# A change to a kernel

A Trainium2 kernel in raw Bass. Each change is traced through the code before it is run; then its result is given, and at the end why.

## The inputs

From the reference program:

~~~python
D_MODEL = 1024
BATCH = 1
SEQ = 1024
DEPTH = 1
DEC_BATCH = 8
DEC_SEQ = 8
PAST_LEN = 512
PAGE_SIZE = 128
DIFF_HEADS = 8
DIFF_HEAD_DIM = 64
DIFF_V_DIM = 2 * DIFF_HEAD_DIM
ROT_DIM = DIFF_HEAD_DIM // 4
ROPE_THETA = 500000.0
Q_BLOCK = 128
RET_HEADS = 4
RET_KEY_DIM = 256
RET_VALUE_DIM = 512
RET_THETA = 10000.0
RET_CHUNK = 128
FFN_HIDDEN = ((8 * D_MODEL // 3 + 255) // 256) * 256
NORM_EPS = 1e-5
NEG_INF = -1e30
DIFF_QK_W = DIFF_HEADS * 2 * DIFF_HEAD_DIM
DIFF_V_W = DIFF_HEADS * DIFF_V_DIM
RET_QK_W = RET_HEADS * RET_KEY_DIM
RET_V_W = RET_HEADS * RET_VALUE_DIM
IN_WIDTHS = (DIFF_QK_W, DIFF_QK_W, DIFF_V_W, RET_QK_W, RET_QK_W, RET_V_W, RET_V_W, D_MODEL, D_MODEL)
IN_W = sum(IN_WIDTHS)
kernel_name = "hybrid_diffattn_retention_decode_step"
F32 = jnp.float32
_drawn_inputs = setup_inputs
def setup_inputs(seed: int = 0) -> dict:
    key = jax.random.key(seed)
    ks = jax.random.split(key, 24)
    n_pages = PAST_LEN // PAGE_SIZE
    n_used = DEC_BATCH * n_pages
    n_phys = n_used + n_used // 4
    page_table = jax.random.permutation(ks[0], n_phys)[:n_used].reshape(DEC_BATCH, n_pages).astype(jnp.int32)
    def nrm(k, shape, scale):
        return scale * jax.random.normal(k, shape, F32)
    return {
        "x_prompt": nrm(ks[1], (BATCH, SEQ, D_MODEL), 1.0),
        "x_sample": nrm(ks[2], (DEC_BATCH, DEC_SEQ, D_MODEL), 1.0),
        "cache_k": nrm(ks[3], (DEPTH, n_phys, PAGE_SIZE, DIFF_HEADS, 2, DIFF_HEAD_DIM), 1.0),
        "cache_v": nrm(ks[4], (DEPTH, n_phys, PAGE_SIZE, DIFF_HEADS, DIFF_V_DIM), 1.0),
        "state_ret": nrm(ks[5], (DEPTH, DEC_BATCH, RET_HEADS, RET_KEY_DIM, RET_VALUE_DIM), 0.5),
        "page_table": page_table,
        "norm_mix_g": 1.0 + nrm(ks[6], (DEPTH, D_MODEL), 0.02),
        "w_in": nrm(ks[7], (DEPTH, D_MODEL, IN_W), D_MODEL ** -0.5),
        "b_gate": nrm(ks[8], (DEPTH, 2 * D_MODEL), 0.02),
        "lambda_q1": nrm(ks[9], (DEPTH, DIFF_HEAD_DIM), 0.1),
        "lambda_k1": nrm(ks[10], (DEPTH, DIFF_HEAD_DIM), 0.1),
        "lambda_q2": nrm(ks[11], (DEPTH, DIFF_HEAD_DIM), 0.1),
        "lambda_k2": nrm(ks[12], (DEPTH, DIFF_HEAD_DIM), 0.1),
        "subln_g": 1.0 + nrm(ks[13], (DEPTH, DIFF_V_DIM), 0.02),
        "w_pa": nrm(ks[14], (DEPTH, DIFF_V_W, D_MODEL), DIFF_V_W ** -0.5),
        "w_pb": nrm(ks[15], (DEPTH, RET_V_W, D_MODEL), RET_V_W ** -0.5),
        "w_o": nrm(ks[16], (DEPTH, D_MODEL, D_MODEL), D_MODEL ** -0.5),
        "norm_ffn_g": 1.0 + nrm(ks[17], (DEPTH, D_MODEL), 0.02),
        "w_gu": nrm(ks[18], (DEPTH, D_MODEL, 2 * FFN_HIDDEN), D_MODEL ** -0.5),
        "w_down": nrm(ks[19], (DEPTH, FFN_HIDDEN, D_MODEL), FFN_HIDDEN ** -0.5),
        "norm_final_g": 1.0 + nrm(ks[20], (D_MODEL,), 0.02),
    }
def setup_inputs(seed=0):
    import zlib
    import numpy as np
    out = dict(_drawn_inputs(seed))
    spreads = {}
    factors = {'b_gate': 8.0,
     'lambda_q1': 8.0,
     'lambda_k1': 8.0,
     'subln_g': 6.538,
     'norm_ffn_g': 4.284,
     'norm_final_g': 2.957}
    for name, (base, spread) in spreads.items():
        noise = np.random.default_rng([zlib.crc32(name.encode()), seed]).standard_normal(out[name].shape)
        drawn = base * np.exp(spread * noise) if base else spread * noise
        out[name] = __import__('jax').numpy.asarray(drawn.astype(out[name].dtype))
    for name, factor in factors.items():
        out[name] = (out[name] * factor).astype(out[name].dtype)
    return out
~~~

## The kernel

This version passes the check below. Parts that the changes do not touch are left out, as marked.

~~~python
import math
from contextlib import ExitStack
import numpy as np
import concourse.bass as bass
from concourse import mybir
F = mybir.dt.float32
R = mybir.dt.float32r
I32 = mybir.dt.int32
BF = mybir.dt.bfloat16
ALU = mybir.AluOpType
ACT = mybir.ActivationFunctionType
AX = mybir.AxisListType
D = 1024
TP = 1024
DB, DS = 8, 8
TS = DB * DS
T = TP + TS
# ... lines 18 to 24 left out
RH, RK, RV = 4, 256, 512
CH = 128
NC = TP // CH
# ... lines 28 to 38 left out
QA, KA, VA, QR, KR, VR = 0, 1024, 2048, 3072, 4096, 5120
PW = N_TM * WN
# ... lines 41 to 100 left out
        self.i, self.per, self.at = i, per, self.n
# ... lines 102 to 112 left out
def hybrid_layer(nc, x_prompt, x_sample, cache_k, cache_v, state_ret, page_table, norm_mix_g, w_in, b_gate,
# ... lines 114 to 120 left out
    proj = nc.dram_tensor("proj", [T, PW], F).ap()
# ... lines 122 to 172 left out
    psum = ctx.enter_context(nc.psum_tensor("psum", [128, 8, 512], F))
# ... lines 174 to 198 left out
    def w_source(w):
# ... lines 200 to 203 left out
        if w < W_O:
            half, n = divmod(w - W_PB, 2)
# ... lines 206 to 208 left out
        chunk, n = divmod(w - W_DN, 2)
        k0 = sum(DOWN_K[:chunk])
        return w_down[0].rearrange("(k p) n -> p k n", p=128)[:, k0:k0 + DOWN_K[chunk], n * WN:(n + 1) * WN]
    def load_half(sp, src, h, nk=KD):
# ... lines 213 to 344 left out
        p, (full, free, bank) = rows(t), norm_banks[tag]
# ... lines 346 to 432 left out
    def sp_project(sp):
# ... lines 434 to 453 left out
        def store(i, j, t, n_roped, n_raw):
# ... lines 455 to 460 left out
            sp.dma_start(proj[t * 128:t * 128 + rows(t), bass.ds(col, WN)],
# ... lines 462 to 699 left out
    def att_rows(half, col):
        h, c = divmod(half, 2)
        return proj[c * HALF:(c + 1) * HALF, col + h * 128:col + (h + 1) * 128].rearrange("(b p) d -> p b d", p=128)
# ... lines 703 to 711 left out
    def sp_vr_attention(sp):
        def store_unit(u):
# ... lines 714 to 718 left out
            sp.dma_start(proj[t * 128:t * 128 + rows(t), VR + j * WN:VR + (j + 1) * WN],
                         edge[0:rows(t), u % 3 * WN:(u % 3 + 1) * WN]).then_inc(stored[u % 3], 16)
        def store_half(half):
            h, c = divmod(half, 2)
            sp.wait_ge(a_ready, half + 1)
            sp.dma_start(a_t[h * 128:(h + 1) * 128, c * HALF:(c + 1) * HALF], a_out[half % 2]).then_inc(a_stored[half % 2], 16)
        def copy_rows(n):
# ... lines 726 to 731 left out
            sp.dma_start(out, proj[t * 128:t * 128 + rows(t), col:col + D]).then_inc(copied, 16)
# ... lines 733 to 737 left out
        for n in range(STEPS):
            h, j = divmod(n, NQ)
# ... lines 740 to 791 left out
    def pe_vr_attention(pe):
# ... lines 793 to 796 left out
        def scores(n):
            h, qb = divmod(n, NQ)
# ... lines 799 to 824 left out
        def values(n):
            h, qb = divmod(n, NQ)
# ... lines 827 to 1039 left out
    s_prob = acc1[:, 5632:5632 + PAST + DS]
# ... lines 1041 to 1048 left out
    v_own = gain[0:DS, 0:D]
# ... lines 1050 to 1076 left out
    class Beside:
# ... lines 1078 to 1080 left out
        def to(self, kg):
            while self.at is not None and self.at < kg:
                self.at = next(self.steps, None)
# ... lines 1084 to 1127 left out
    def sp_load_decode(sp):
        for s in range(3):
            sp.wait_ge(stored[s], 16 * (1 + 4 * NT // 3))
        for x, col in ((q_new, QA), (k_new, KA)):
            sp.dma_start(x, proj[TP:T, col:col + D]).then_inc(new_loaded, 16)
# ... lines 1133 to 1138 left out
    def sp_kr_decode(sp):
        def store_unit(u):
            w, t = W_KR + u // NT, u % NT
            sp.wait_ge(roped, 4 * NT + 2 + u + 1)
            sp.dma_start(proj[t * 128:t * 128 + rows(t), w * WN:(w + 1) * WN],
                         edge[0:rows(t), u % 3 * WN:(u % 3 + 1) * WN]).then_inc(stored[u % 3], 16)
        def load_own(s):
            sp.dma_start(v_own, proj[TP + DS * s:TP + DS * (s + 1), VA:VA + D]).then_inc(vo_loaded, 16)
# ... lines 1147 to 1157 left out
        beside = Beside(unit_steps())
        numbers = first_pages
        for s in range(DB):
# ... lines 1161 to 1168 left out
            for p in range(NPG):
                beside.to(at + 5 * p + 2)
# ... lines 1171 to 1174 left out
            beside.to(at + 29)
        beside.to(at + 30)
# ... lines 1177 to 1181 left out
        beside.to(math.inf)
        sp.wait_ge(s_out_t_full, DB)
        sp_load_v(sp, 1)
    def pe_kr_decode(pe):
# ... lines 1186 to 1210 left out
        def scores_new(s):
            for e in range(2):
                for j in range(4):
                    last = nc.tensor.matmul(psum[32 * j:32 * j + 32, SN, 0:DS], queries(4 * e + j),
                                            k_new_t[:, 4 * e + j, s * DS:(s + 1) * DS], start=e == 0, stop=e == 1)
            last.then_inc(s_full, 1)
        def weights(s):
            pe.wait_ge(s_comb_ready, s + 1)
            pe.wait_ge(s_mix_ready, s)
            for b in range(NPG + 1):
                m = 128 if b < NPG else DS
# ... lines 1222 to 1224 left out
        def outputs(s):
# ... lines 1226 to 1228 left out
            for p in range(NPG + 1):
                if p < NPG:
                    pe.wait_ge(pg_loaded[p], 16 * (2 * s + 2))
                for j in range(4):
# ... lines 1233 to 1236 left out
                    else:
                        last = nc.tensor.matmul(out, s_mix_t[0:DS, NPG, 16 * j:16 * j + 16], v_own[:, cols],
# ... lines 1239 to 1270 left out
    def act_kr_decode(act):
# ... lines 1272 to 1282 left out
        beside = Beside(unit_steps())
        for s in range(DB):
            at = dec_kg(s)
            for p in range(NPG):
                beside.to(at + 5 * p)
                page(s, p)
            beside.to(at + 22)
            act.wait_ge(s_max, s + 1)
            act.wait_ge(s_mix_full, s)
            nc.scalar.activation(s_prob, psum[:, ST:ST + 2, :].rearrange("p b n -> p (b n)")[:, 0:PAST + DS],
                                 ACT.Exp, bias=neg_max[0][:, 0:1], accum_out=sums[0][:, 0:1]).then_inc(s_exp, 1)
            beside.to(at + 25)
# ... lines 1295 to 1297 left out
            nc.scalar.copy(s_mix_t[0:DS, NPG, :], psum[0:DS, BM, NPG * TS:(NPG + 1) * TS]).then_inc(s_mix_ready, 1)
            beside.to(at + 29)
# ... lines 1300 to 1302 left out
        beside.to(math.inf)
    def dve_kr_decode(dve):
# ... lines 1305 to 1341 left out
        def widen(s):
            dve.wait_ge(s_full, s)
            for c in range(2):
                r = slice(c * DHD, (c + 1) * DHD)
                wide = q_wide[r, :].rearrange("p (e y) -> p e y", y=144)[:, :, 0:128].rearrange("p e (j x) -> p e j x", x=32)
                last = nc.vector.tensor_scalar(
                    wide[:, :, :, c * DS:(c + 1) * DS],
                    q_new_t[r, :, s * DS:(s + 1) * DS].rearrange("p (e j) t -> p e j t", j=4), DHD ** -0.5, None, ALU.mult)
            last.then_inc(wide_ready, 1)
        beside = Beside(unit_steps())
        widen(0)
        for s in range(DB):
            at = dec_kg(s)
            beside.to(at + 20)
            flat = psum[:, ST:ST + 2, :].rearrange("p b n -> p (b n)")
            dve.wait_ge(s_full, s + 1)
            dstep.done(nc.vector.tensor_tensor(flat[:, PAST:PAST + DS], flat[:, PAST:PAST + DS], comb[:, TS + 2:TS + 2 + DS],
                                               ALU.add))
            dstep.wait(dve)
            nc.vector.tensor_reduce(neg_max[0][:, 0:1], flat[:, 0:PAST + DS], AX.X, ALU.max, negate=True).then_inc(s_max, 1)
# ... lines 1362 to 1368 left out
            beside.to(at + 32)
            dve.wait_ge(s_out_t_full, s + 1)
            for e in range(2):
                last = nc.vector.tensor_scalar(
                    o_new.rearrange("p (j e) t -> p e j t", e=2)[:, e, :, s * DS:(s + 1) * DS],
                    psum[:, BQ, e * 136:e * 136 + 128].rearrange("p (j x) -> p j x", x=32)[:, :, 0:DS], 1.0, None,
# ... lines 1375 to 1380 left out
        beside.to(math.inf)
# ... lines 1382 to 1390 left out
    KT = RK // 128
    VT = RV // 128
    CHB = RH * NC
    BT, BO, BU, BR, BG, BN, BA = 0, 1, 2, 3, 4, 6, 7
# ... lines 1395 to 1397 left out
    assert LAG + BEAT * CHB == 24 * ROWS
# ... lines 1399 to 1405 left out
    n_state = [fm_view(128, KT, RV) for _ in range(4)]
    state = fm_view(128, KT, RV)
    r_rows = fm_view(128, RV)
    qk_t = fm_view(128, 2 * KT, 128)
    rv_in_at = fm_at[0]
    rv_in = fm_view(128, RV)
    own_v = fm_view(128, RV)
    rq_in, rk_in = fm_view(128, RK), fm_view(128, RK)
    nr_rows = fm_view(128, RV)
    nv_in = nr_rows[0:TS, :]
    rv_at = fm_at[0]
    fm_view(128, RV)
# ... lines 1418 to 1420 left out
    nqk_t = gain[:, 768:1024].rearrange("p (k n) -> p k n", n=TS)
# ... lines 1422 to 1430 left out
    rv_high, rv_low = (tail_r[:, KD * 128 + a:KD * 128 + a + RV] for a in (rv_at, rv_in_at))
    q_own = xs_flat[:, 256:512].rearrange("p (k b r) -> p k b r", k=KT, r=16)
    k_dec_high, k_dec_low = (tail_r[:, 512 + RK * s:512 + RK * (s + 1)] for s in range(2))
    SG0 = 2 * T
    own_k = edge[:, 2944:3200]
    n_decay = edge[0:TS, 3200:3200 + TS]
    r_sq = [o_square_sum[s][:, 0:1] for s in range(2)]
    nr_var = sums[0][:, 0:1]
    root_v, root_y, root_z, root_seed = (x[:, 0:1] for x in (o_var, o_rstd, o_newton, o_seed))
    rc_loaded = sem("rc_loaded")
    rv_loaded = sem("rv_loaded")
    own_k_loaded = sem("own_k_loaded")
    own_v_loaded = sem("own_v_loaded")
    gate_mul = sem("gate_mul")
    rd_loaded = [sem("rd_loaded0"), sem("rd_loaded1")]
    rg_loaded = sem("rg_loaded")
    rg_stored = sem("rg_stored")
    rt_full = sem("rt_full")
    rt_read = sem("rt_read")
    kv_split = sem("kv_split")
    qk_full = sem("qk_full")
    pt_ready = sem("pt_ready")
    upd_full = sem("upd_full")
    state_ready = sem("state_ready")
    ro_full = sem("ro_full")
    rsq_ready = sem("rsq_ready")
    rvar_ready = sem("rvar_ready")
    rnorm_ready = sem("rnorm_ready")
    rr_full = sem("rr_full")
    r_ready = sem("r_ready")
    state_stored = sem("state_stored")
    n_loaded = sem("n_loaded")
    ng_loaded = sem("ng_loaded")
    n_stored = sem("n_stored")
    ns_loaded = [sem(f"ns_loaded{s}") for s in range(4)]
    ns_stored = [sem(f"ns_stored{s}") for s in range(4)]
    nt_full = sem("nt_full")
    nt_read = sem("nt_read")
    nq_ready = sem("nq_ready")
    nqk_full = sem("nqk_full")
    np_ready = sem("np_ready")
    own_ready = sem("own_ready")
    nu_full = sem("nu_full")
    ns_ready = sem("ns_ready")
    nr_full = sem("nr_full")
    nr_read = sem("nr_read")
    nn_ready = sem("nn_ready")
    nrr_full = sem("nrr_full")
    n_ready = sem("n_ready")
    def gate_bank(q):
        return {3 * ROWS - 2: BA, 3 * ROWS - 1: BG}.get(q, BG + q % 2)
    def row_bank(c):
        return BN if c == CHB - 1 else BR
    def gate_holder(q):
        return max(v for v in range(3 * ROWS - 3) if gate_bank(v) == gate_bank(q))
    def chunk_kg(c):
        return LAG + BEAT * c
    QUAD_BANKS = (BO, BR, BN, BA)
    QUAD_AT = {}
    for g in range(2 * RH):
        mark = 24 * (4 * g + 1) + 14
        at = mark if g == 0 else chunk_kg(-(-(mark - 11 - LAG) // BEAT)) + 11
        QUAD_AT[at], QUAD_AT[at + 6] = 2 * g, 2 * g + 1
    STORE_AT = {at + 8 + 2 * j: (n // 2, j) for at, n in QUAD_AT.items() if n % 2 for j in range(4)}
    RELOAD_AT = {at + 9: (g + 1, j) for at, (g, j) in STORE_AT.items()}
    HIGH_AT = [3, 6, 15, 16, 18, 20, 22]
    LOW_AT = [5, 8, 17, 18, 20, 22, 23]
    LOAD_AT = {11: 3, 13: 4, 20: 5, 22: 6, 23: 7}
    def state_rows(x, i, b):
        return x[0, b, i, :, :].rearrange("(k p) e -> p k e", p=128)
    def gate_rows(x, i, n):
        return x[i * RV:(i + 1) * RV, n * 128:(n + 1) * 128].rearrange("(b e) n -> e b n", e=128)
    def sample_rows(x, i):
        return x[i * RV:(i + 1) * RV, TP:T].rearrange("(b e) n -> e b n", e=128)
    def sp_load_qk_inputs(sp, i):
        sp.wait_ge(ns_ready, 2 * DB * i)
        for x, col in ((nq_in, QR), (nk_in, KR)):
            sp.dma_start(x, proj[TP:T, i * RK + col:(i + 1) * RK + col]).then_inc(n_loaded, 16)
    def sp_load_inputs(sp, i):
        sp.dma_start(n_decay, c_ret_new[i]).then_inc(n_loaded, 16)
        sp.dma_start(n_qdec, c_ret_qdec[i]).then_inc(n_loaded, 16)
    def sp_load_own_rows(sp, i):
        sp.wait_ge(nrr_full, i)
        sp.dma_start(nv_in, proj[TP:T, i * RV + VR:(i + 1) * RV + VR]).then_inc(n_loaded, 16)
    def sp_gates(sp):
        def wait_gates(i):
            for s in range(2):
                sp.wait_ge(gate_stored[s], 16 * (1 + 2 * (i + 1)))
        def load_state(g, j):
            if g >= 1:
                sp.wait_ge(ns_stored[j], 16 * g)
            if g < 2 * RH:
                sp.dma_start(n_state[j], state_rows(state_ret, g // 2, g % 2 * 4 + j)).then_inc(ns_loaded[j], 16)
        def store_state(g, j):
            sp.wait_ge(ns_ready, 8 * g + 4 + j + 1)
            sp.dma_start(state_rows(ret_sample, g // 2, g % 2 * 4 + j), n_state[j]).then_inc(ns_stored[j], 16)
        def store_gate(row):
            s = row % 2
            sp.wait_ge(gate_ready, row + 1)
            sp.dma_start(gates[row * 128:(row + 1) * 128, :], edge[:, s * T:(s + 1) * T]).then_inc(gate_stored[s], 16)
        def load_decay(i):
            if i >= 2:
                sp.wait_ge(rnorm_ready, NC * (i - 1))
                sp.wait_ge(state_ready, 2 * NC * (i - 1))
                sp.wait_ge(ns_ready, 2 * DB * (i - 1))
            sp.dma_start(decay[i % 2], c_ret[i]).then_inc(rd_loaded[i % 2], 16)
        def load_chunk(c):
            if c >= 1:
                sp.wait_ge(rt_full, c)
                sp.wait_ge(kv_split, 4 * c - 2)
# ... lines 1541 to 1550 stand in the diff
        def load_own_keys(g):
            if g == 0:
                sp.wait_ge(bank_full, G_FM)
            sp.wait_ge(own_ready, g + 1)
            sp.wait_ge(nu_full, 8 * g)
            for j in range(4):
                sp.dma_start(own_k[32 * j:32 * j + DS, :], own_rows(g, j, RK, KR)).then_inc(own_k_loaded, 16)
        def load_own_values(g):
            sp.wait_ge(nu_full, 8 * g)
            for j in range(4):
                sp.dma_start(own_v[32 * j:32 * j + DS, :], own_rows(g, j, RV, VR)).then_inc(own_v_loaded, 16)
        def store_rows(c):
            sp.wait_ge(r_ready, c + 1)
            sp.dma_start(gate_rows(r_t, c // NC, c % NC), r_gate).then_inc(rg_stored, 16)
        def load_gate(c):
            sp.wait_ge(rg_stored, 16 * c)
            if c % NC == 0:
                wait_gates(c // NC)
            sp.dma_start(r_gate, gate_rows(gates, c // NC, c % NC)).then_inc(rg_loaded, 16)
        def gate_steps():
            for row in range(ROWS):
                g, r = divmod(row, 4)
                i = row // 8
                for x in range(24):
                    yield 24 * row + x
                    if x == 5 and row:
                        store_gate(row - 1)
                    if x == 16 and r == 1:
                        load_w(sp, W_FM + row // 4 + 2)
                    if (row, x) == (0, 9):
                        load_own_keys(0)
                    if 24 * row + x in STORE_AT:
                        store_state(*STORE_AT[24 * row + x])
                    if 24 * row + x in RELOAD_AT:
                        load_state(*RELOAD_AT[24 * row + x])
                    if (r, x) == (3, 1) and g + 1 < 2 * RH:
                        load_own_keys(g + 1)
                        load_own_values(g + 1)
                    if row % 8 == 5 and x == 9:
                        sp.wait_ge(n_stored, 16 * i)
                        wait_gates(i)
                        sp.dma_start(nr_gate, sample_rows(gates, i)).then_inc(ng_loaded, 16)
                    if row % 8 == 7 and x == 3 and i + 1 < RH:
                        sp_load_qk_inputs(sp, i + 1)
                        sp_load_inputs(sp, i + 1)
                    if row % 8 == 7 and x == 9 and i + 1 < RH:
                        sp_load_own_rows(sp, i + 1)
                    if row % 8 == 7 and x == 11:
                        sp.wait_ge(n_ready, i + 1)
                        sp.dma_start(sample_rows(r_t, i), nr_gate).then_inc(n_stored, 16)
                    if (row, x) == (ROWS - 2, 23):
                        sp.wait_ge(s_a_stored, 16)
                        for j in range(3):
                            sp.wait_ge(ns_stored[j], 16 * 2 * RH)
                        sp_refill(sp, 0, 0)
                        sp_refill(sp, 0, 1)
                    if (row, x) == (ROWS - 1, 9):
                        sp.wait_ge(ns_stored[3], 16 * 2 * RH)
                        sp_refill(sp, 0, 2)
                    if row == ROWS - 1 and x in LOAD_AT:
                        sp_refill(sp, 0, LOAD_AT[x])
            yield 24 * ROWS + 5
            sp.wait_ge(upd_full, 2 * CHB)
            sp.dma_start(edge[:, SG:SG + T], gates[G_A:G_A + 128, :]).then_inc(sg_loaded, 16)
            store_gate(ROWS - 1)
        for s in range(2):
            sp.sem_inc(gate_stored[s], 16)
        sp.wait_ge(a_ready, 2 * DH)
        for j in range(4):
            load_state(0, j)
# ... lines 1621 to 1627 stand in the diff
        beside = Beside(gate_steps())
        beside.to(LAG + 2)
        load_chunk(1)
        for c in range(CHB):
            at = chunk_kg(c)
# ... lines 1633 to 1641 stand in the diff
            if c % NC == NC - 1:
                sp.wait_ge(state_ready, 2 * c + 2)
                sp.dma_start(ret_prompt[0, 0, c // NC, :, :].rearrange("(k p) e -> p k e", p=128), state).then_inc(
                    state_stored, 16)
            beside.to(at + 16)
            if c + 2 < CHB:
                load_chunk(c + 2)
            if c % NC == 2 and 2 <= c // NC + 1 < RH:
                load_decay(c // NC + 1)
        beside.to(math.inf)
        store_rows(CHB - 1)
        sp.wait_ge(rg_stored, 16 * CHB)
        sp.wait_ge(state_stored, 16 * RH)
        sp.wait_ge(n_stored, 16 * RH)
        for s in range(2):
            sp.wait_ge(gate_stored[s], 16 * (1 + ROWS // 2))
    def pe_gates(pe):
        issued = {"inner": 0, "rows": 0, "quads": 0}
        def sample_piece(row, x):
            g, r = divmod(row, 4)
            i, m = divmod(row, 8)
            if (m, x) == (0, 12):
                pe.wait_ge(n_loaded, 80 * (i + 1) if i else 32)
                pe.wait_ge(n_ready, i)
                for src, a in ((nq_in, 0), (nk_in, KT)):
                    for b in range(KT):
# ... lines 1668 to 1675 stand in the diff
                last.then_inc(nqk_full, 1)
            if (r, x) == (1, 6):
# ... lines 1678 to 1684 stand in the diff
                for b in range(KT):
                    for j in range(4):
                        last = nc.tensor.matmul(psum[32 * j:32 * j + 16, BA, :], q_own[:, b, g % 2 * 4 + j, :],
                                                n_state[j][:, b, :], start=m == 5 and b == 0, stop=b == KT - 1)
                last.then_inc(nr_full, 1)
            if 24 * row + x in QUAD_AT:
                quad = QUAD_AT[24 * row + x]
                of, b = divmod(quad, 2)
                if b == 0:
                    pe.wait_ge(own_ready, of + 2)
                    pe.wait_ge(own_v_loaded, 64 * (of + 1))
                    pe.wait_ge(nr_read, 3 * (of // 2) + (3 if of % 2 else 1))
                pe.wait_ge(rnorm_ready, issued["inner"])
                pe.wait_ge(r_ready, issued["rows"])
                pe.wait_ge(ns_ready, 4 * quad)
                for q, bank in enumerate(QUAD_BANKS):
                    nc.tensor.matmul(psum[:, bank, :], own_k[32 * q:32 * q + DS, b * 128:(b + 1) * 128],
                                     own_v[32 * q:32 * q + DS, :], start=True, stop=True,
                                     tile_position=(32 * q, 0)).then_inc(nu_full, 1)
                issued["quads"] += 1
            if (m, x) == (7, 4):
                pe.wait_ge(nn_ready, i + 1)
                pe.wait_ge(ns_ready, 2 * DB * (i + 1))
                for v in range(VT):
                    last = nc.tensor.transpose(psum[:, BN, v * 128:(v + 1) * 128], nr_rows[:, v * 128:(v + 1) * 128],
                                               ident[:, :])
                last.then_inc(nrr_full, 1)
        def last_row():
            row = ROWS - 1
            w, m, s = W_FM + row // 4, row % 4, row // 4 % 2
            for k in range(KD):
                for c, (a, width) in enumerate(CHUNKS):
                    q = 3 * row + c
                    if k == 0 and c == 1:
                        pe.wait_ge(ns_ready, 2 * DB * RH)
                    elif k == 0:
                        pe.wait_ge(bank_free, RING + G_FM + gate_holder(q) + 1)
                    sample_piece(row, 3 * k + c)
                    for n, (wt, x) in enumerate(((w_h, xt_h1), (w_h, xt_l1), (w_l, xt_h1))):
                        last = nc.tensor.matmul(psum[:, gate_bank(q), 0:width], wt[s][:, k, m * 128:(m + 1) * 128],
                                                x[:, k, a:a + width], start=k == 0 and n == 0, stop=k == KD - 1 and n == 2)
                    if k == KD - 1:
                        last.then_inc(bank_full, 1)
                    elif c == 2:
                        last.then_inc(xt_free, 1)
                    yield
        def gate_groups():
            for q in range(3 * ROWS - 3):
                row, c = divmod(q, 3)
                w, m, s, (a, width) = W_FM + row // 4, row % 4, row // 4 % 2, CHUNKS[c]
                if q == 0:
# ... lines 1736 to 1755 left out
        def transposes(c):
            pe.wait_ge(rc_loaded, 32 * (c + 1))
            pe.wait_ge(pt_ready, c)
            for x, a in ((rq_in, 0), (rk_in, KT)):
                for k in range(KT):
# ... lines 1761 to 1763 left out
        def products(c):
            pe.wait_ge(rt_read, c + 1)
            for k in range(KT):
                last = nc.tensor.matmul(psum[:, BT, 0:128], qk_t[:, KT + k, :], qk_t[:, k, :], start=k == 0,
                                        stop=k == KT - 1)
            last.then_inc(qk_full, 1)
        def update(c, k):
# ... lines 1771 to 1774 left out
            last.then_inc(upd_full, 1)
        def inner(c):
# ... lines 1777 to 1780 left out
            for n, (weights, values) in enumerate(((p_high, rv_high), (p_low, rv_high), (p_high, rv_low))):
                last = nc.tensor.matmul(psum[:, BO, :], weights, values, start=n == 0, stop=c % NC == 0 and n == 2)
            if c % NC == 0:
                last.then_inc(ro_full, 1)
        def across(c):
            for k in range(KT):
                last = nc.tensor.matmul(psum[:, BO, :], qk_t[:, k, :], state[:, k, :], start=False, stop=k == KT - 1)
            last.then_inc(ro_full, 1)
        def rows_out(c):
# ... lines 1790 to 1793 left out
            if c == CHB - 1:
# ... lines 1795 to 1807 left out
        for c in range(CHB):
# ... lines 1809 to 1813 left out
            if c % NC:
# ... lines 1815 to 1818 left out
            if c + 1 < CHB:
                transposes(c + 1)
            gate(4)
            if c + 1 < CHB:
                products(c + 1)
            gate(7)
        rows_out(CHB - 1)
        pe.wait_ge(state_ready, 2 * CHB)
    def act_gates(act):
        def sample_piece(row, x):
            g, r = divmod(row, 4)
            i, m = divmod(row, 8)
            if (m, x) == (0, 14):
                act.wait_ge(nt_full, i + 1)
# ... lines 1833 to 1835 left out
                nc.scalar.copy(nqk_t, psum[:, BN, 0:2 * KT * TS].rearrange("p (k n) -> p k n", n=TS)).then_inc(nt_read, 1)
# ... lines 1837 to 1843 left out
                nc.scalar.copy(nr_rows, psum[:, BA, :]).then_inc(nr_read, 1)
            if (m, x) == (5, 11):
                act.wait_ge(nr_read, 3 * i + 2)
                nc.scalar.activation(psum[:, BA, :], nr_rows, ACT.Square, accum_out=nr_var).then_inc(nr_read, 1)
        def unit(q):
            row, c = divmod(q, 3)
            a, width = CHUNKS[c]
            act.wait_ge(bank_full, G_FM + q + 1)
            if row < 16:
                if c == 0:
                    act.wait_ge(gate_stored[row % 2], 16 * (row // 2 + 1))
                if q >= 2:
                    act.wait_ge(gate_mul, q - 1)
                nc.scalar.activation(edge[:, SG0 + 384 * (q % 2):SG0 + 384 * (q % 2) + width],
                                     psum[:, gate_bank(q), 0:width], ACT.Sigmoid)
                nc.scalar.copy(edge[:, row % 2 * T + a:row % 2 * T + a + width],
                               psum[:, gate_bank(q), 0:width]).then_inc(sg_ready, 1)
                act.wait_ge(sg_ready, q + 1)
                act.sem_inc(bank_free, 1)
            else:
                if c == 0:
                    act.wait_ge(gate_stored[row % 2], 16 * (row // 2 + 1))
                    if row == 16:
                        act.wait_ge(gate_mul, 48)
                        act.wait_ge(const_loaded, 48)
                nc.scalar.activation(edge[:, row % 2 * T + a:row % 2 * T + a + width], psum[:, gate_bank(q), 0:width],
                                     ACT.Sigmoid, bias=bias[:, row - 16:row - 15]).then_inc(bank_free, 1)
                if c == 2:
                    act.wait_ge(bank_free, RING + G_FM + q + 1)
                    act.sem_inc(gate_ready, 1)
        def gate_steps():
            for row in range(ROWS):
                for x in range(24):
                    yield 24 * row + x
                    if x % 8 == 0 and (row or x) and (row < ROWS - 1 or x == 0):
                        unit(3 * row + x // 8 - 1)
                    sample_piece(row, x)
                    if row == ROWS - 1 and x in HIGH_AT:
                        act_refill(act, 0, HIGH_AT.index(x))
            yield 24 * ROWS
            for c in range(3):
                unit(3 * ROWS - 3 + c)
            act_refill(act, 0, KD - 1)
        beside = Beside(gate_steps())
        def chunk_t(c):
            act.wait_ge(rt_full, c + 1)
            act.wait_ge(ro_full, c)
            nc.scalar.copy(qk_t, psum[:, BT, :].rearrange("p (k n) -> p k n", n=128)).then_inc(rt_read, 1)
        def chunk_decay(c):
            i = c // NC
            act.wait_ge(rd_loaded[i % 2], 16 * (i // 2 + 1))
# ... lines 1895 to 1900 stand in the diff
            nc.scalar.copy(rv_high, rv_in).then_inc(kv_split, 1)
        beside.to(LAG - 7)
        chunk_t(0)
        chunk_decay(0)
        beside.to(LAG - 3)
        values_high(0)
        for c in range(CHB):
            at = chunk_kg(c)
            beside.to(at + 4)
            act.wait_ge(ro_full, c + 1)
            act.wait_ge(rr_full, c)
            act.wait_ge(rvar_ready, c - 1 if c else 0)
            nc.scalar.activation(r_rows, psum[:, BO, :], ACT.Square, scale=decay[c // NC % 2][:, 128:129],
# ... lines 1914 to 1919 stand in the diff
                beside.to(at + 13)
                values_high(c + 1)
        beside.to(math.inf)
    def dve_root(dve, z, seed):
        v, y = root_v, root_y
        dstep.wait(dve)
        dstep.done(nc.vector.tensor_scalar(seed, v.bitcast(I32), 1, None, ALU.logical_shift_right))
        dstep.wait(dve)
        dstep.done(nc.vector.tensor_scalar(y.bitcast(I32), seed, -1.0, float(0x5f3759df), ALU.mult, ALU.add))
        dstep.wait(dve)
        for c in (-3.0, -12.0, -768.0):
            dstep.done(nc.vector.scalar_tensor_tensor(z, y, v, y, ALU.mult, ALU.mult))
            dstep.wait(dve)
            dstep.done(nc.vector.scalar_tensor_tensor(y, z, c, y, ALU.add, ALU.mult))
            dstep.wait(dve)
        dstep.done(nc.vector.tensor_scalar(y, y, -1.0 / 8192.0, None, ALU.mult))
        dstep.wait(dve)
    def dve_gates(dve):
        def sample_piece(row, x):
            g, r = divmod(row, 4)
            i, m = divmod(row, 8)
            if (m, x) == (0, 16):
                dve.wait_ge(nt_read, i + 1)
                dve.wait_ge(n_loaded, 80 * (i + 1))
                dve.wait_ge(nr_full, 2 * i)
                for b in range(KT):
# ... lines 1946 to 1957 stand in the diff
                    last = nc.vector.tensor_tensor(
                        np_t.rearrange("p (j r) -> p j r", r=32)[:, :, 8 * h:8 * h + 8],
                        psum[0:TS, BN, 32 * h:32 * h + 32].rearrange("p (j t) -> p j t", t=DS),
                        n_decay[:, 32 * h:32 * h + 32].rearrange("p (j t) -> p j t", t=DS), ALU.mult)
                last.then_inc(np_ready, 1)
            if 24 * row + x - 1 in QUAD_AT:
                quad = QUAD_AT[24 * row + x - 1]
                of, b = divmod(quad, 2)
                dve.wait_ge(rd_loaded[of // 2 % 2], 16 * (of // 4 + 1))
                dve.wait_ge(nr_full, of + 1)
                for q, bank in enumerate(QUAD_BANKS):
                    dve.wait_ge(nu_full, 4 * quad + q + 1)
                    s = n_state[q][:, b, :]
                    nc.vector.scalar_tensor_tensor(s, s, decay[of // 2 % 2][:, 131:132], psum[:, bank, :], ALU.mult,
                                                   ALU.add).then_inc(ns_ready, 1)
            if (m, x) == (5, 9):
# ... lines 1974 to 1980 stand in the diff
                nc.vector.tensor_scalar(nr_rows, nr_rows, root_y, None, ALU.mult).then_inc(nn_ready, 1)
                dve.wait_ge(nn_ready, i + 1)
            if (m, x) == (7, 6):
                dve.wait_ge(nrr_full, i + 1)
                dve.wait_ge(ng_loaded, 16 * (i + 1))
                turned = psum[:, BN, :].rearrange("p (v j r) -> p v j r", v=VT, r=32)
                for h in range(2):
                    rows_h = nr_gate[:, :, 32 * h:32 * h + 32].rearrange("p v (j t) -> p v j t", t=DS)
                    last = nc.vector.tensor_tensor(rows_h, turned[:, :, :, 8 * h:8 * h + 8], rows_h, ALU.mult)
                last.then_inc(n_ready, 1)
        def unit(q):
            row, c = divmod(q, 3)
            a, width = CHUNKS[c]
            raw = edge[:, row % 2 * T + a:row % 2 * T + a + width]
            dve.wait_ge(sg_ready, q + 1)
            nc.vector.tensor_tensor(raw, raw, edge[:, SG0 + 384 * (q % 2):SG0 + 384 * (q % 2) + width],
                                    ALU.mult).then_inc(gate_mul, 1)
            if c == 2:
                dve.wait_ge(gate_mul, q + 1)
                dve.sem_inc(gate_ready, 1)
        def gate_steps():
            for row in range(ROWS):
                for x in range(24):
                    yield 24 * row + x
                    if x % 8 == 0 and 0 < 3 * row + x // 8 <= 48:
                        unit(3 * row + x // 8 - 1)
                    sample_piece(row, x)
                    if row == ROWS - 1 and x in LOW_AT:
                        dve_refill(dve, 0, LOW_AT.index(x))
        dve.wait_ge(a_ready, 2 * DH)
        dve.wait_ge(bank_full, G_FM)
        for s in range(2):
            dve.wait_ge(a_stored[s], 16 * DH)
        dstep.done(nc.vector.memset(q_own, 0.0))
        nc.vector.memset(own_k, 0.0).then_inc(own_ready, 1)
        dstep.wait(dve)
        beside = Beside(gate_steps())
        def between(c):
            i = c // NC
            dve.wait_ge(rd_loaded[i % 2], 16 * (i // 2 + 1))
            dve.wait_ge(qk_full, c + 1)
            dve.wait_ge(ro_full, c)
            dstep.done(nc.vector.tensor_tensor(p_t, psum[:, BT, 0:128], decay[i % 2][:, 0:128], ALU.mult))
            dstep.done(nc.vector.tensor_tensor(p_high, psum[:, BT, 0:128], decay[i % 2][:, 0:128], ALU.mult))
            dstep.wait(dve)
            nc.vector.tensor_tensor(p_low, p_t, p_high.bitcast(F), ALU.subtract).then_inc(pt_ready, 1)
        def keys_low(c):
            i = c // NC
            dve.wait_ge(kv_split, 4 * c + 1)
            nc.vector.scalar_tensor_tensor(k_dec_low, rk_in, decay[i % 2][:, 129:130], k_dec_high.bitcast(F), ALU.mult,
                                           ALU.subtract).then_inc(kv_split, 1)
        def values_low(c):
            dve.wait_ge(kv_split, 4 * c + 3)
            nc.vector.tensor_tensor(rv_low, rv_in, rv_high.bitcast(F), ALU.subtract).then_inc(kv_split, 1)
        def new_state(c, k):
            i, n = divmod(c, NC)
            dve.wait_ge(upd_full, 2 * c + k + 1)
            dve.wait_ge(ro_full, c + 1)
            if n == 0:
                dve.wait_ge(state_stored, 16 * i)
                last = nc.vector.tensor_copy(state[:, k, :], psum[:, BU, :])
            else:
                last = nc.vector.scalar_tensor_tensor(state[:, k, :], state[:, k, :], decay[i % 2][:, 130:131],
                                                      psum[:, BU, :], ALU.mult, ALU.add)
            last.then_inc(state_ready, 1)
        def gated(c):
            dve.wait_ge(rr_full, c + 1)
            dve.wait_ge(rg_loaded, 16 * (c + 1))
            slot = r_gate.rearrange("p b n -> p (b n)")
            nc.vector.tensor_tensor(slot, psum[:, row_bank(c), :], slot, ALU.mult).then_inc(r_ready, 1)
        def normalise(c):
            dve.wait_ge(rsq_ready, c + 1)
            dstep.done(nc.vector.tensor_scalar(root_v, r_sq[c % 2], 1.0 / RV, EPS, ALU.mult, ALU.add))
            z, seed = psum[:, BR, 0:1], psum[:, BR, 1:2]
            dve_root(dve, z, seed.bitcast(I32))
            dve.sem_inc(rvar_ready, 1)
            nc.vector.tensor_scalar(r_rows, psum[:, BO, :], decay[c // NC % 2][:, 128:129], root_y, ALU.mult,
                                    ALU.mult).then_inc(rnorm_ready, 1)
        beside.to(LAG - 5)
        keys_low(0)
        beside.to(LAG - 3)
        between(0)
        beside.to(LAG - 2)
        values_low(0)
        for c in range(CHB):
            at = chunk_kg(c)
            beside.to(at + 4)
# ... lines 2068 to 2074 stand in the diff
            if c + 1 < CHB:
                beside.to(at + 11)
                keys_low(c + 1)
                beside.to(at + 14)
                values_low(c + 1)
                beside.to(at + 16)
                between(c + 1)
        beside.to(math.inf)
        gated(CHB - 1)
        dve_refill(dve, 0, KD - 1)
    def xin(n, width):
        if n < NT:
            return gain[:, 0:width] if n % 2 == 0 else edge[:, T:T + width]
        return edge[:, 0:width] if n % 2 else edge[:, T:T + width]
    h_keep = nc.dram_tensor("h_keep", [T, D], F).ap()
    READ_BY = {"A11": "c11", "S2": "u2", "A12": "c11", "S3": "u3", "S1": "u4", "A22": "c21", "S4": "c12"}
    def fast_no(n, name):
        return 7 * (n - FRONT) + OPERANDS[False].index(name)
    s1_sum, s2_sum = (gain[:, 512 * i:512 * (i + 1)].rearrange("p (k n) -> p k n", n=128) for i in range(2))
    part_a, part_b = edge[:, 0:HT], edge[:, HT:T]
    def part_c(n):
        return edge[:, T * (1 + n % 2):T * (1 + n % 2) + HT]
    def part_d(n):
        return edge[:, T * (1 + n % 2) + HT:T * (2 + n % 2)]
    def halves(x):
        return x.rearrange("p (c n) -> p c n", c=2)
    def both(n, name):
        bank = 2 * (fast_no(n, name) % 4)
        return psum[:, bank:bank + 2, 0:HC]
    def op_h(o):
        return w_h[0][:, o % SLOTS, :].rearrange("p (k n) -> p k n", n=128)
    def op_l(o):
        return w_l[0][:, o % SLOTS, :].rearrange("p (k n) -> p k n", n=128)
    def op_source(n, name):
        if name in ("S1", "S2"):
            return s1_sum if name == "S1" else s2_sum
        up, h = {"A11": (0, 0), "A12": (0, 1), "A21": (1, 0), "A22": (1, 1), "S3": (1, 0), "S4": (0, 1)}[name]
        return stage[h][:, :, 256 * up + 128 * (n % 2):256 * up + 128 * (n % 2) + 128]
    def t_piece(t, k, low):
        i = 4 * (t - 1) + k
        if low:
            return tail_r[:, 2 * HT + HT * i:2 * HT + HT * (i + 1)]
        if i >= 14:
            return tail_r[:, HT * (i - 14):HT * (i - 13)]
        x = (w_h if i < 7 else w_l)[1][:, :, :].rearrange("p k n -> p (k n)")
        return x[:, HT * (i % 7):HT * (i % 7 + 1)]
    def t_sum(t, k):
        i = 4 * (t - 1) + k
        return tail_f[:, 2 * HT + HT * i:2 * HT + HT * (i + 1)]
    def x_piece(name, k, low):
        if name[0] == "T":
            return t_piece(int(name[1]), k, low)
# ... lines 2127 to 2280 left out
    def pe_finish(pe):
# ... lines 2282 to 2313 left out
        def product(n, name, x):
            o, no = operand(n, name), fast_no(n, name)
            if no >= 4:
                m, j = divmod(no - 4, 7)
# ... lines 2318 to 2377 left out
        for w in range(W_DN, N_W):
            c, n = divmod(w - W_DN, 2)
# ... lines 2380 to 2387 left out
    def act_finish(act):
# ... lines 2389 to 2472 left out
        for w in range(W_DN, N_W):
            c, n = divmod(w - W_DN, 2)
# ... lines 2475 to 2489 left out
    def dve_finish(dve):
# ... lines 2491 to 2657 left out
        for w in range(W_DN, N_W):
            c, n = divmod(w - W_DN, 2)
# ... lines 2660 to 2700 left out
def tables():
    f = np.float32
    pos = np.concatenate([np.arange(TP), np.tile(np.arange(DS) + PAST, DB)]).astype(f)
# ... lines 2704 to 2718 left out
    tok = i % DS
    new = np.arange(TS)
    comb = (np.arange(TS)[None, :] == ((i // 32 + i % 32 // 16 * 4) * DS + tok)[:, None]).astype(f)
    own = np.where(np.arange(DS)[None, :] <= tok[:, None], 0.0, NEG)
    comb = np.concatenate([comb, (i // DS % 2 == 0)[:, None], (i // DS % 2 == 1)[:, None], own], 1).astype(f)
# ... lines 2724 to 2729 left out
    nrel = new[None, :] % DS - new[:, None] % DS
    same = new[None, :] // DS == new[:, None] // DS
    for h in range(RH):
# ... lines 2733 to 2736 left out
        ret[h, :, 131] = np.exp(DS * lg[h])
        ret[h, :, 132] = np.exp((DS - 1 - i % DS) * lg[h]) * k_scale
        ret_new[h, :, 0:TS] = np.where(same & (nrel >= 0), np.exp(lg[h] * np.maximum(nrel, 0)), 0) * k_scale
        qdec[h] = np.exp((new % DS + 1) * lg[h])[None, :]
# ... lines 2741 to 2746 left out
_OUTS = [(1, TP, D), (DB, DS, D), (1, 1, TP, DH, 2, DHD), (1, 1, TP, DH, DV), (1, 1, RH, RK, RV),
         (1, DB, DS, DH, 2, DHD), (1, DB, DS, DH, DV), (1, DB, RH, RK, RV)]
# ... lines 2749 to 2762 left out
~~~

## The check

Each version is built for the chip and then run in the instruction-level simulator with its race detector on. The run must end, and the outputs must be finite and agree with the reference within bounds. A version can fail by a data race, a semaphore race, a deadlock, NaN or inf, wrong values, a read of memory that it has not written, or a refusal by the build. The simulator fills memory that was never written with NaN and refuses most reads of bytes that still belong to an earlier tile. The race detector takes semaphore waits and drains, with what follows from them, as order. Queue order serves between TensorE's matmuls and transposes, except in the row-tile case below; on another engine it does not order a compute instruction's write after an earlier compute instruction's read, whatever the distance. It also counts as data races, when nothing orders them, two engines on one PSUM bank and 32-partition quadrant, reads included; two matmuls from different row tiles of one tiling mode into one bank and quadrant; and two Pool instructions in which different Q7 cores both read or both write the same 16 partitions, the cores being counted from each operand's start partition. A wait on an engine's compute instruction covers its earlier compute instructions. Most reads of SBUF or PSUM bytes last written under another tensor's name are refused, padding included.

## Change 1, to the kernel above

~~~diff
--- before.py
+++ after.py
@@ -1541,10 +1541,8 @@
             i, n = divmod(c, NC)
             for x, col in ((rq_in, QR), (rk_in, KR)):
                 sp.dma_start(x, proj[n * 128:(n + 1) * 128, i * RK + col:(i + 1) * RK + col]).then_inc(rc_loaded, 16)
-        def load_values(c):
-            sp.wait_ge(upd_full, 2 * c)
-            i, n = divmod(c, NC)
-            sp.dma_start(rv_in, proj[n * 128:(n + 1) * 128, i * RV + VR:(i + 1) * RV + VR]).then_inc(rv_loaded, 16)
+        def load_first_values():
+            sp.dma_start(rv_in, proj[0:128, VR:RV + VR]).then_inc(rv_loaded, 16)
         def own_rows(g, j, width, col):
             row = TP + 32 * (g % 2) + DS * j
             return proj[row:row + DS, g // 2 * width + col:(g // 2 + 1) * width + col]
@@ -1621,7 +1619,7 @@
         load_decay(0)
         load_decay(1)
         load_chunk(0)
-        load_values(0)
+        load_first_values()
         load_own_values(0)
         for s in range(2):
             sp.wait_ge(a_stored[s], 16 * DH)
@@ -1633,9 +1631,6 @@
             beside.to(at + 6)
             if c:
                 store_rows(c - 1)
-            beside.to(at + 10)
-            if c + 1 < CHB:
-                load_values(c + 1)
             beside.to(at + 12)
             load_gate(c)
             beside.to(at + 14)
@@ -1668,8 +1663,9 @@
                         last = nc.tensor.transpose(psum[:, BN, (a + b) * TS:(a + b + 1) * TS],
                                                    src[:, b * 128:(b + 1) * 128], ident[0:TS, 0:TS])
                 last.then_inc(nt_full, 1)
-            if (m, x) == (0, 17):
+            if (m, x) == (0, 20):
                 pe.wait_ge(nt_read, i + 1)
+                pe.wait_ge(nq_ready, i + 1)
                 for b in range(KT):
                     last = nc.tensor.matmul(psum[0:TS, BN, 0:TS], nqk_t[:, KT + b, :], nqk_t[:, b, :], start=b == 0,
                                             stop=b == KT - 1)
@@ -1678,7 +1674,6 @@
                 pe.wait_ge(ns_ready, 8 * g)
                 if m == 1:
                     pe.wait_ge(np_ready, i + 1)
-                    pe.wait_ge(nq_ready, i + 1)
                     nc.tensor.matmul(psum[:, BA, :], np_t, nv_in, start=True, stop=False)
                 for j in range(4):
                     pe.wait_ge(ns_loaded[j], 16 * (g + 1))
@@ -1895,6 +1890,10 @@
             act.wait_ge(rc_loaded, 32 * (c + 1))
             act.wait_ge(upd_full, 2 * c)
             nc.scalar.activation(k_dec_high, rk_in, ACT.Copy, scale=decay[i % 2][:, 129:130]).then_inc(kv_split, 1)
+        def load_values(c):
+            act.wait_ge(upd_full, 2 * c)
+            i, n = divmod(c, NC)
+            nc.scalar.dma_start(rv_in, proj[n * 128:(n + 1) * 128, i * RV + VR:(i + 1) * RV + VR]).then_inc(rv_loaded, 16)
         def values_high(c):
             act.wait_ge(rv_loaded, 16 * (c + 1))
             act.wait_ge(kv_split, 4 * c + 2)
@@ -1914,6 +1913,7 @@
                                  accum_out=r_sq[c % 2]).then_inc(rsq_ready, 1)
             if c + 1 < CHB:
                 beside.to(at + 9)
+                load_values(c + 1)
                 chunk_decay(c + 1)
                 beside.to(at + 11)
                 chunk_t(c + 1)
@@ -1946,12 +1946,11 @@
                     for h in range(2):
                         last = nc.vector.tensor_tensor(
                             q_own[:, b, 4 * h:4 * h + 4, 8 * h:8 * h + 8],
-                            nqk_t[:, b, 32 * h:32 * h + 32].rearrange("p (j t) -> p j t", t=DS),
+                            psum[:, BN, b * TS + 32 * h:b * TS + 32 * h + 32].rearrange("p (j t) -> p j t", t=DS),
                             n_qdec[:, 32 * h:32 * h + 32].rearrange("p (j t) -> p j t", t=DS), ALU.mult)
                 last.then_inc(nq_ready, 1)
-            if (m, x) == (0, 20):
+            if (m, x) == (0, 23):
                 dve.wait_ge(nqk_full, i + 1)
-                dve.wait_ge(nq_ready, i + 1)
                 dstep.done(nc.vector.memset(np_t, 0.0))
                 dstep.wait(dve)
                 for h in range(2):
@@ -1974,7 +1973,7 @@
                 dve.wait_ge(nr_full, 2 * (i + 1))
                 dve.wait_ge(nr_read, 3 * i + 1)
                 nc.vector.tensor_tensor(nr_rows, nr_rows, psum[:, BA, :], ALU.add).then_inc(nr_read, 1)
-            if (m, x) == (5, 15):
+            if (m, x) == (5, 19):
                 dve.wait_ge(nr_read, 3 * i + 3)
                 dstep.done(nc.vector.tensor_scalar(root_v, nr_var, 1.0 / RV, EPS, ALU.mult, ALU.add))
                 dve_root(dve, root_z, root_seed)
@@ -2068,7 +2067,7 @@
             if c:
                 gated(c - 1)
             new_state(c, 0)
-            beside.to(at + 7)
+            beside.to(at + 6 if at % 8 == 2 else at + 7)
             normalise(c)
             beside.to(at + 9)
             new_state(c, 1)
~~~

### Trace

**Step 1. Hunks in order.**
1. SP `load_values(c)` becomes `load_first_values()`, chunk 0 only: `rv_in`, `proj`, `rv_loaded`.
2. Its call site in the SP prologue changes.
3. SP loses the call at `at + 10`, with its wait on `upd_full`.
4. The PE key-query product moves from x=17 to x=20 and gains `nq_ready`; bank `BN`.
5. PE (1, 6) loses the `nq_ready` wait; `q_own`.
6. ACT gains `load_values(c)`: `upd_full` wait, DMA into `rv_in`.
7. ACT calls it at `at + 9`, before `chunk_decay(c + 1)`.
8. DVE builds `q_own` from `psum[:, BN, ...]` instead of `nqk_t`; the `np_t` piece moves from x=20 to x=23 and drops `nq_ready`.
9. The sample root moves from (5, 15) to (5, 19).
10. `normalise(c)` goes to `at + 6` where `at % 8 == 2`.

**Step 2. First value load.** The old call with c=0 waited on `upd_full` ≥ 0, which is empty, and read `proj[0:128, VR:RV + VR]`. The new line reads the same slice and adds 16 to `rv_loaded`. Nothing changes.

**Step 3. Can the ACT load overwrite `rv_in` too early?** Readers in chunk c are ACT `nc.scalar.copy(rv_high, rv_in)` (third `kv_split` count) and DVE `values_low` (fourth). `load_values(1)` waits for `upd_full` ≥ 2, a middle trip such as `load_values(16)` for 32, and the last, `load_values(31)`, for 62. The update needs both `rv_high` and `rv_low`. Its PE wait is left out, but the old SP load rested on the same count, and that wait is unedited. The new wait has the same value for the same chunk, so the write follows these reads.

**Step 4. Is `rv_loaded` still unambiguous?** Load c+1 is issued after ACT itself passed `act.wait_ge(rv_loaded, 16 * (c + 1))` in `values_high(c)`. Only one load is ever in flight: the count is 16 before load 1, 32 before load 2, 512 after load 31. SP makes the first 16 and ACT the rest, never concurrently. The DMA page's warning about two transfers sharing a semaphore does not apply.

**Step 5. Does ACT know that `proj` was written?** SP waited for its stores in its own stream; ACT did not visibly do so. ACT has passed `rv_loaded` ≥ 16, set by a DMA that SP issued after those waits. That carries SP's earlier order to ACT. The exact SP waits for VR stores are left out, but chunk 0 already reads VR in rows 0 to 127 under them, and no `proj` store is printed in `sp_gates`. A plain copy from the ACT queue is HWDGE in the Trainium skill's DMA page, without cast, so it is legal.

**Step 6. Can the new ACT wait stall the loop?** The next call, `chunk_decay(c + 1)`, already has `act.wait_ge(upd_full, 2 * c)` for its own c, thus the identical value. ACT blocks no earlier and no longer. `values_high(c + 1)` comes at `at + 13`, after the issue at `at + 9`.

**Step 7. What did SP use its removed `upd_full` wait for?** Each later SP transfer is tested for its own guard.
- `load_chunk(c)` waits `rt_full` c and `kv_split` 4c−2: transposes, `k_dec_high` and `keys_low` of chunk c−1 are covered.
- `load_decay(i)` waits `rnorm_ready`, `state_ready` and `ns_ready`. `rnorm_ready` of the last old chunk follows `rsq_ready`, so earlier ACT scale reads are covered too.
- State stores wait `state_ready` or `ns_ready`; own keys and own values wait `nu_full`; `load_gate` waits `rg_stored`.
- The reload of `edge[:, SG:SG + T]` keeps its own `sp.wait_ge(upd_full, 2 * CHB)`.
- Refills wait on `ns_stored`, and refill bodies are left out. Their printed guards match the `n_state` area, and chunk 31 would still be using the retention buffers under the old count of 62, so that count could not have protected those.

No printed transfer loses its order.

**Step 8. `BN` in the sample head.** PE at (0, 12) transposes into columns 0 to 255: q in blocks 0 and 1, k in 2 and 3. ACT copies all four and increments `nt_read`. DVE waits `nt_read` ≥ i+1 before its new read, so ACT and DVE are not on the bank together. The read `b * TS + 32 * h` takes columns 0, 32, 64, 96 with width 32, exactly q blocks 0 and 1; the copy had no scale, so values match. The instruction has one PSUM and one SBUF tensor input, which VectorE permits. Shapes on both sides are 128 × 4 × 8.

**Step 9. Does the product overwrite q before DVE reads it?** PE writes columns 0 to 63 of `BN`, under `nt_read` and now `pe.wait_ge(nq_ready, i + 1)`. `nq_ready` is on the last of DVE's four instructions and covers the earlier ones. The quads also use `BN`, but their marks start at row 4g+1, x=14, past (1, 6). No intruder lies between x=12 and x=23.

**Step 10. Removed `nq_ready` waits.** At (1, 6) PE reads `q_own` after having passed the same wait at (0, 20) in its own stream. On DVE, `nqk_full` comes from a PE matmul issued behind `nq_ready`, so `memset(np_t)` is still ordered after the q work. `q_own` is rewritten behind `nr_full` ≥ 2i, after the former head's readers.

**Step 11. Cycle risk from the new PE wait.** PE at kg 192i+20 needs DVE's body at kg 192i+16, which needs ACT at 14 and PE at 12. DVE's `n_loaded` ≥ 80(i+1) is fed for i ≥ 1 by SP at row 8i−1, x=3 and x=9; for i=0 no such call is printed in `sp_gates`' step list, and the issuing lines are left out. DVE at 23 needs PE at 20, and PE at 30 needs DVE at 23. Each edge points backwards in schedule position, with at least three groups of room.

**Step 12. Sample root four groups later.** Suspicion: it may now fall after `normalise(c)` and before `gated(c)`, overwriting shared `root_y` while `normalise`'s last instruction still reads it, since DVE queue order does not cover that. If LAG is 64 and BEAT 22 (values left out), chunk 3 starts at 130 and the body at 139 does fall there. The code first writes `root_v`, whose former readers ended in a `dstep.wait`. Then `dve_root` opens with `dstep.wait(dve)` on that new instruction, and a wait on an engine's compute instruction covers its earlier compute instructions. The `root_y` write comes after it, so the old read is finished. Afterwards `dve.wait_ge(nn_ready, i + 1)` protects the other direction. PE needs `nn_ready` only at (7, 4).

**Step 13. `normalise` one group earlier.** When `at % 8 == 2`, `at + 6` is a multiple of 8, so the DVE body there, `unit` on `edge` or a sample piece, now follows. `rsq_ready` comes from ACT at `at + 4`, before ACT's own body at `at + 6`. `BR` is written only after `gated(c - 1)` and a `dstep` wait; later quads sit at `at + 11` and `at + 17`. No order or value changes.

**Step 14. Forecast.** No fault is found. The riskiest new access is DVE's direct read of `BN` beside PE's overwrite, closed by `pe.wait_ge(nq_ready, i + 1)` at (0, 20). Second is ACT's load of `rv_in`, closed by `act.wait_ge(upd_full, 2 * c)`. Remaining doubt lies in the unprinted refill and PE update lines. The version should pass.

Verdict before the run: it passes the check (chance of passing: 87 in 100).

### Result

The version passed the check.

## Why change 1 passed

A near version failed with a data race:

~~~text
PsumBankConflict: PSUM bank conflict (core 0): DVE READ(psum) and the earlier PE WRITE(psum) both use PSUM bank 6, partitions 0-31, and nothing orders them: the earlier instruction is PE instruction #4810 and engine DVE is only synchronized with PE instructions through #4805.
Prior Instruction I-8892 :  PE Matmult out=[dt.float32@psum_set+3328:[[4096, 64], [1, 64]]] in=[dt.float32@gain_set+832:[[1088, 128], [1, 64]], dt.float32@gain_set+960:[[1088, 128], [1, 64]]] start_tensor_calc=False stop_tensor_calc=True tile_size=(128, 64) tile_position=(0, 0)  update:S[nqk_full]++1
[cut]
~~~

From that version to this one (the hunks that bear on the fault; 4 others are left out):

~~~diff
--- before.py
+++ after.py
@@ -1665,8 +1664,9 @@
                                                    src[:, b * 128:(b + 1) * 128], ident[0:TS, 0:TS])
                 last.then_inc(nt_full, 1)
-            if (m, x) == (0, 17):
+            if (m, x) == (0, 20):
                 pe.wait_ge(nt_read, i + 1)
+                pe.wait_ge(nq_ready, i + 1)
                 for b in range(KT):
-                    last = nc.tensor.matmul(psum[0:TS, BN, NQK:NQK + TS], nqk_t[:, KT + b, :], nqk_t[:, b, :], start=b == 0,
+                    last = nc.tensor.matmul(psum[0:TS, BN, 0:TS], nqk_t[:, KT + b, :], nqk_t[:, b, :], start=b == 0,
                                             stop=b == KT - 1)
                 last.then_inc(nqk_full, 1)
@@ -1941,5 +1940,5 @@
             i, m = divmod(row, 8)
             if (m, x) == (0, 16):
-                dve.wait_ge(nt_full, i + 1)
+                dve.wait_ge(nt_read, i + 1)
                 dve.wait_ge(n_loaded, 80 * (i + 1))
                 dve.wait_ge(nr_full, 2 * i)
~~~

The easiest place to break was bank `BN` (6) in the sample head. DVE now builds `q_own` straight from PSUM at (0, 16), while PE's key-query product goes into the same bank. `pe.wait_ge(nq_ready, i + 1)` at (0, 20) keeps the product behind DVE's reads. `dve.wait_ge(nt_read, i + 1)` keeps DVE off the bank until ACT has copied it.

The near version shows what the first line prevents. Its PE instruction #4810 is the product's second matmul: it reads `gain_set+832` and `+960`, writes at 3328 = 6·512 + 256 (the old `NQK` columns) and raises `nqk_full`. It had waited at (0, 17) only for `nt_read`. The DVE read is not named; likely it is a `q_own` read, which had waited on `nt_full`, and DVE was synchronized with PE only through #4805. Separate columns did not help. The deciding rule, in the message and the Trainium skill's PSUM page, goes by bank and 32-partition quadrant. The move to columns 0 to 63 is then safe too, because the q data has already been read.

The other new access, ACT's load of `rv_in`, stands behind `act.wait_ge(upd_full, 2 * c)`, the value that the removed SP load used.

The trace in hindsight. The forecast was right. Step 9 decided it, with step 8: `nq_ready` before the product and `nt_read` before DVE's read are the waits that the near version lacked at those places. One number is false: step 11's "at least three groups of room". PE at 12 to ACT at 14, and ACT at 14 to DVE at 16, leave two groups; every edge still points backwards, so its finding stands. Steps 3 and 7 rested on the left-out PE update wait and refill bodies, step 11 on unprinted first loads, and step 12 on assumed values of LAG and BEAT. The pass shows no race or deadlock there under the check; chip behaviour was not run.

To carry over. When an engine is moved from an SBUF copy to reading the PSUM bank itself, check that the next matmul into that bank and quadrant waits for that read, and that the copying engine is ordered with it, even when the columns differ.
